# A change to a kernel

A Trainium2 kernel in raw Bass. Each change is traced through the code before it is run; then its result is given, and at the end why.

## The inputs

From the reference program:

~~~python
D_MODEL = 1024
BATCH = 1
SEQ = 256
DEPTH = 2
GRID_W = 64
CTX_LEN = 256
N_MIXERS = 2
HEAD_DIM = 64
NORM_EPS = 1e-6
ATTN_SCALE = HEAD_DIM ** -0.5
A_HEADS = 16
A_KV_HEADS = 4
A_GROUP = A_HEADS // A_KV_HEADS
A_WIDTH = A_HEADS * HEAD_DIM
A_KV_WIDTH = A_KV_HEADS * HEAD_DIM
A_IN = 2 * A_WIDTH + 2 * A_KV_WIDTH
ROPE_THETA = 10000.0
ROPE_AXIS_DIM = HEAD_DIM // 2
ROPE_HALF = ROPE_AXIS_DIM // 2
Q_BLOCK = 128
B_HEADS = 16
B_WIDTH = B_HEADS * HEAD_DIM
B_IN = 4 * B_WIDTH
WIN_R = 8
WIN_C = 16
N_A_LAYERS = (DEPTH + N_MIXERS - 1) // N_MIXERS
N_B_LAYERS = DEPTH // N_MIXERS
N_HEADS = 16
HEAD_DIM_2 = D_MODEL // N_HEADS
MOBA_BLOCK = 256
MOBA_TOPK = 3
N_BUCKETS = 32
MAX_DISTANCE = 128
D_FF = 2816
N_EXPERTS = 8
TOP_K = 2
D_FF_EXPERT = 3584
N_DENSE = (DEPTH + 1) // 2
N_MOE = DEPTH // 2
RMS_EPS = 1e-6
NEG_BIG = -1e30
_drawn_inputs = setup_inputs
def setup_inputs(seed=0):
    out = dict(first_inputs(seed))
    for name, value in second_inputs(seed + 1).items():
        if name != "x":
            out[name + "_2"] = value
    return out
def setup_inputs(seed=0):
    import zlib
    import numpy as np
    out = dict(_drawn_inputs(seed))
    spreads = {}
    factors = {'norm_g': 8.0,
     'a_q_norm_g': 4.456,
     'a_k_norm_g': 8.0,
     'b_rpb': 34.095,
     'final_norm_2': 7.937}
    for name, (base, spread) in spreads.items():
        noise = np.random.default_rng([zlib.crc32(name.encode()), seed]).standard_normal(out[name].shape)
        drawn = base * np.exp(spread * noise) if base else spread * noise
        out[name] = __import__('jax').numpy.asarray(drawn.astype(out[name].dtype))
    for name, factor in factors.items():
        out[name] = (out[name] * factor).astype(out[name].dtype)
    return out
~~~

## The kernel

This version passes the check below. Parts that the changes do not touch are left out, as marked.

~~~python
from contextlib import ExitStack
import numpy as np
import concourse.bass as bass
from concourse import mybir
ALU = mybir.AluOpType
ACT = mybir.ActivationFunctionType
AX = mybir.AxisListType
F32 = mybir.dt.float32
F32R = mybir.dt.float32r
I32 = mybir.dt.int32
U32 = mybir.dt.uint32
P = 128
D = 1024
CH = D // P
TOK = 256
TT = TOK // P
# ... lines 17 to 24 left out
EXP, FE = 8, 3584
# ... lines 26 to 28 left out
MODS = [(0, (0, 2)), (0, (1, 3)), (0, (4, 5)), (1, (0, 2)), (1, (1, 3)), (1, (4, 5))]
# ... lines 30 to 33 left out
TILE = 32
WIDE, NARROW = 3, 2
RANK_AT = [0, 4, 1, 2, 5, 3, 6, 7]
FIRST_VISITS = [WIDE, NARROW, WIDE, WIDE, NARROW, WIDE]
WIDE_RANKS = 4
SLOTS = WIDE * TILE
MORE = NARROW * TILE
MAXOVER = 6
VISITS = EXP + MAXOVER
# ... lines 43 to 50 left out
V_NORM, V_BMOD, V_MIX, V_FFN, V_C, V_FINAL = 0, 16, 64, 80, 96, 112
NVEC = 120
def shape_constants():
    f = np.float32
    tok = np.arange(TOK)
    inv = f(10000.0) ** (-np.arange(0, 32, 2, dtype=f) / f(32))
    ang = np.stack([(tok // GRID_W).astype(f)[:, None] * inv, (tok % GRID_W).astype(f)[:, None] * inv], 1)
# ... lines 58 to 66 left out
    keep = np.concatenate([np.eye(P), near, strict, np.where(strict > 0, 0.0, NEG)], 1).astype(f)
# ... lines 68 to 74 left out
    thresholds = np.repeat(SLOTS + MORE * np.arange(OVERS), EXP)
    row = np.concatenate([np.arange(P), tie, thresholds, np.tile(e, OVERS), RANK_AT])[None, :]
    route = np.concatenate([(q < k).astype(f), np.broadcast_to(row, (P, row.shape[1])).astype(f)], 1)
    spread = (np.arange(P)[:, None] % 32 == np.arange(4)[None, :]).astype(f)
    return keep, once, onehot, np.ascontiguousarray(route), np.ascontiguousarray(spread)
R_TIE = 2 * P
R_FROM = R_TIE + EXP
R_EXPERT = R_FROM + OVERS * EXP
R_RANK = R_EXPERT + OVERS * EXP
R_END = R_RANK + EXP
# ... lines 85 to 91 stand in the diff
    ff1, ff3, ff2 = A["w1_2"][0], A["w3_2"][0], A["w2_2"][0]
    router = A["router_2"][0]
    units, at, unit_at = [], {}, {}
    def one_unit(name, w, cb, half):
        at.setdefault(name, len(units))
        unit_at[name, cb, half] = len(units)
        rows, cols = slice(half * 512, half * 512 + 512), slice(cb * 512, cb * 512 + 512)
        units.append((w[rows, cols].rearrange("(c p) n -> p c n", p=P), 4))
# ... lines 100 to 130 left out
    def columns_by_half(name, w):
        at[name] = len(units)
        for half in range(2):
            for cb in range(2):
                unit_at[name, cb, half] = len(units)
                rows, cols = slice(half * 512, half * 512 + 512), slice(cb * 512, cb * 512 + 512)
                units.append((w[rows, cols].rearrange("(c p) n -> p c n", p=P), 4))
# ... lines 138 to 142 left out
    def ff_unit(kind, j):
        ff_at[kind, j] = len(units)
        if kind == 2:
            units.append((ff2[j * 256:(j + 1) * 256, :].rearrange("(c p) n -> p c n", p=P), 2))
        else:
            w = ff1 if kind == 1 else ff3
# ... lines 149 to 168 left out
    for name in ("mod0", "a_in", "a_out", "b_in", "b_out", "qkv0", "o0", "ff", "qkv1", "o1"):
# ... lines 170 to 179 left out
        if name == "ff":
            for j in range(HF):
                for kind in (1, 3):
                    group_engine.append("dve")
                    used_by[ff_at[kind, j]] = ("group_product_ready", len(group_engine))
# ... lines 185 to 252 left out
    with top:
        semaphores = {}
        def sem(name):
            if name not in semaphores:
                semaphores[name] = top.enter_context(nc.semaphore(name))
            return semaphores[name]
        def sb(name, shape, dt=F32, ctx=top):
            return ctx.enter_context(nc.sbuf_tensor(name, shape, dt))
        bank = [top.enter_context(nc.psum_tensor(f"bank{i}", [P, 512], F32)) for i in range(8)]
        xs = sb("xs", [P, 2 * TT, D])
# ... lines 263 to 266 left out
        eye = ident[:, 0:P]
# ... lines 268 to 273 left out
        diag = sb("diag", [P, 2 * TT, P])
        root_row = diag[:, TT:2 * TT, :].rearrange("p t n -> p (t n)")
        gate_b = sb("gate_b", [P, 2, D])
        route = sb("route", [P, R_END])
# ... lines 278 to 320 left out
        v_b = sb("v_b", [P, 2 * TT, D], F32, lay_b)
# ... lines 322 to 330 left out
        v_2 = sb("v_2", [P, TT, D], F32, lay_2)
# ... lines 332 to 342 left out
        act_f = sb("act_f", [P, WIDE, 512])
        xe = sb("xe", [P, CH, SLOTS])
        act_s = sb("act_s", [P, WIDE, 512])
        act_t = sb("act_t", [P, WIDE * FE // 4])
        y_row = sb("y_row", [P, WIDE, D // 4])
        pick = sb("pick", [P, TT, SLOTS])
        pick_g = sb("pick_g", [P, TT, WIDE * P])
        pick_gt = sb("pick_gt", [P, WIDE, TOK])
        current = sb("current", [P, 6])
        visits = sb("visits", [P, VISITS + 1, 6])
        logit = sb("logit", [P, TT, EXP])
        best = sb("best", [P, TT, EXP])
        best_i = sb("best_i", [P, TT, EXP], U32)
# ... lines 356 to 370 left out
        base_tmp = sb("base_tmp", [P, EXP, 6, EXP])
        over_hot = sb("over_hot", [P, MAXOVER, OVERS * EXP])
        over_of = sb("over_of", [P, MAXOVER, EXP])
        over_base = sb("over_base", [P, MAXOVER])
# ... lines 375 to 387 stand in the diff
            return act_t[:, (2 * t + half) * 512:(2 * t + half + 1) * 512]
        def ring_slot(n):
            s = n % RING
            if s < 3:
# ... lines 392 to 397 left out
        visit_units = [(kind, p, c) for p in range(2) for kind in (1, 3) for c in range(CH)]
# ... lines 399 to 409 left out
        def turned_hidden(p, q, t):
            first, width = PASSES[p]
            g, k = divmod(q, width // P)
            c = WIDE * PASSES[0][1] * p + t * width + k * P + g * TILE
            return act_t[:, c:c + TILE]
# ... lines 415 to 419 left out
        def hidden_place(p, t):
            width = PASSES[p][1]
            c = WIDE * PASSES[0][1] * p + t * width
            return act_t[:, c:c + width]
        def result_bank(t, last=False):
# ... lines 425 to 503 left out
                   "diag": {st: norm_tiles[st] for st in whole}}
# ... lines 505 to 552 left out
        rows_turned = [q for q in range(len(MODS)) if MODS[q][1] != (4, 5)]
# ... lines 554 to 580 left out
        def _(sp):
# ... lines 582 to 612 left out
            def load_expert_unit(n, e):
                kind, p, c = visit_units[n]
# ... lines 615 to 627 left out
            for n in range(NS):
                if n == 2:
                    for tokens, src in ((slice(0, TT), A["x"]), (slice(TT, 2 * TT), A["ctx"])):
                        sp.dma_start(xs[:, tokens, :], src[0].rearrange("(t p) d -> p t d", p=P)).then_inc(sem("x_landed"), 16)
# ... lines 632 to 662 left out
            sp.wait_ge(sem("routed"), 1)
            last_visit = sp.value_load(ids[0:1, 15:16], min_val=EXP - 1, max_val=VISITS - 1)
# ... lines 665 to 670 left out
            for t in range(TT):
                sp.dma_start(out[0, t * P:(t + 1) * P, :], xs[:, TT + t, :]).then_inc(sem("stored"), 16)
            sp.wait_ge(sem("stored"), 16 * TT)
        @block.scalar
        def _(act):
# ... lines 676 to 679 left out
            rows = [(V_C, A["c"].rearrange("l (c p) -> (l c) p", p=P)),
# ... lines 681 to 695 left out
            def split(upto):
                while state["split"] < min(upto, NS):
# ... lines 698 to 704 left out
                    nc.scalar.activation(w_hi[:, split_slot(m), :], raw_unit(m), ACT.Copy).then_inc(hi_ready, 1)
# ... lines 706 to 713 left out
            nc.scalar.activation(prob[0:HEADS, 0, 0:TOK], bank[7][0:HEADS, 0:TOK], ACT.Copy).then_inc(sem("t5_copied"), 1)
# ... lines 715 to 717 left out
            def keep_mod_row(q):
                l, blocks = MODS[q]
                wait_used(act, unit_at[f"mod{l}", blocks[1], 1])
                if q in rows_turned[1:]:
                    act.wait_ge(sem("mod_turned"), rows_turned.index(q))
                if q == 5:
                    act.wait_ge(sem("gate_spread"), 4)
                nc.scalar.activation(mod_row_of(q)[:], mod_bank(q)[:], ACT.Copy).then_inc(sem("mod_row_ready"), 1)
# ... lines 726 to 732 left out
            def norm(st, tiles, x_done, read_before, midway=None):
# ... lines 734 to 738 left out
                for c in range(CH):
# ... lines 740 to 754 left out
                    nc.scalar.activation(h_hi[:, c, 0:tiles * P], work[:, c % 2, 0:tiles * P], ACT.Copy).then_inc(stage_sem["h_hi"], 1)
            def late_norm(st, read_before):
# ... lines 757 to 760 left out
                for c in range(CH):
                    act.wait_ge(*reached(st, "transposed", c + 1))
                    nc.scalar.activation(h_hi[:, c, 0:TOK], late_turned(c), ACT.Copy, scale=late_gain(st, c)).then_inc(stage_sem["h_hi"], 1)
# ... lines 764 to 781 left out
            def attention_by_two(st):
                plan = plans[st]
                ends, n = group_ends(st), len(plan)
                for j in range(n // 2 + 6):
# ... lines 786 to 796 left out
                    for u in (2 * j - 4, 2 * j - 3):
# ... lines 798 to 802 left out
                        nc.scalar.activation(prob_t_slot(u), bank[T_BANK[st][u % 2]][:], ACT.Copy).then_inc(stage_sem["prob_t"], 1)
                    u = 2 * (j - 5) + 1
                    if u in ends:
                        p = ends[u]
                        act.wait_ge(*reached(st, "gated", p + 1))
                        nc.scalar.activation(attended(0, st, p), gated_half(p), ACT.Copy).then_inc(stage_sem["out_hi"], 1)
            def attention_b(evac):
                plan = plans["b"]
                for j in range(B_ROUNDS + 3):
# ... lines 812 to 814 left out
                    for u, i in ((2 * j - 2, 2 * j), (2 * j - 1, 2 * j + 1)):
                        if 0 <= u < len(plan):
# ... lines 817 to 819 left out
                            nc.scalar.activation(prob_t_slot(u), bank[T_BANK["b"][0]][:], ACT.Copy).then_inc(stage_sem["prob_t"], 1)
# ... lines 821 to 827 left out
                    if j % 2 and 0 <= (j - 3) // 2 < PAIRS:
                        p = (j - 3) // 2
                        act.wait_ge(*reached("b", "gated", p + 1))
                        nc.scalar.activation(attended(0, "b", p), gated_half(p), ACT.Copy).then_inc(stage_sem["out_hi"], 1)
            def attention_filled(st, evac):
# ... lines 833 to 838 left out
                for j in range(PAIRS + 3):
# ... lines 840 to 860 left out
                    if 0 <= j - 2 < PAIRS:
                        act.wait_ge(*reached(st, "gated", j - 1))
                        nc.scalar.activation(attended(0, st, j - 2), gated_half(j - 2), ACT.Copy).then_inc(stage_sem["out_hi"], 1)
# ... lines 864 to 898 left out
            def turn_a(cb):
                mods("a_in", cb)
                if 1 <= cb <= 3:
                    for tt in range(4):
# ... lines 903 to 906 left out
                        if cb - 1 < 2:
                            last = nc.scalar.activation(q_a[:, (cb - 1) * 4:cb * 4, cols], src, ACT.Copy, scale=HD ** -0.5)
                        else:
                            last = nc.scalar.activation(k_a[:, :, cols], src, ACT.Copy)
# ... lines 911 to 921 left out
            def evac_b(cb, i, b):
                c = cb % 2 * 4 + i
                if cb < 2:
                    return nc.scalar.activation(q_b[:, c, :].rearrange("p (t n) -> p t n", t=TT), flipped(b),
                                                ACT.Copy, scale=HD ** -0.5)
                if cb < 4:
                    return nc.scalar.activation(k_b[:, c, :], b[:], ACT.Copy)
                if cb < 6:
                    return nc.scalar.activation(v_b[:, i, (cb - 4) * 512:(cb - 3) * 512], b[:], ACT.Copy)
# ... lines 931 to 936 left out
            row_squares("f1", lambda t: xs[:, t, :], late_x("n2", 1), 0)
            row_squares("n2", lambda t: work[:, 2 * t:2 * t + 2, :].rearrange("p a n -> p (a n)"), (sem("f1_gained"), 2), 2)
            def evac_v(st):
                def evac(cb, i, b):
                    act.wait_ge(*reached(st, "diag", TT))
                    return nc.scalar.activation(v_2[:, i, (cb - 4) * 512:(cb - 3) * 512], b[:], ACT.Copy, scale=late_root(st)[:, i:i + 1])
# ... lines 943 to 951 left out
            row_squares("n3", lambda t: xs[:, t, :], late_x("n3", 1), 0)
            g0 = group_at["ff"]
            def copy_low(g):
# ... lines 955 to 957 left out
                for i, b in enumerate(ff_banks(g)):
                    ins = nc.scalar.activation(ff_low(g, i), b[:, TOK:2 * TOK], ACT.Copy)
                ins.then_inc(sem("ff_low_copied"), 1)
            for j in range(HF):
# ... lines 962 to 970 left out
                nc.scalar.activation(hid_hi[:, j % 2, :], hid_f[:, j % 2, :], ACT.Copy).then_inc(sem("ff_hid_hi"), 1)
# ... lines 972 to 974 left out
            row_squares("n4", lambda t: xs[:, t, :], late_x("n4", 1), 0)
# ... lines 976 to 978 left out
            def squares(st, tiles, x_done, scratch):
                for t in range(tiles):
# ... lines 981 to 983 left out
                    nc.scalar.activation(scratch(t), xs[:, t, :], ACT.Square, accum_out=stat[:, t:t + 1]).then_inc(stage_sem["squares"], 1)
            for n, (half, t) in enumerate(((0, 0), (0, 1), (1, 0))):
                act.wait_ge(sem("n5_turned"), n + 1)
                nc.scalar.activation(turned_token(t, half), bank[4 + 2 * t + half][:], ACT.Copy).then_inc(sem("n5_turned_kept"), 1)
# ... lines 988 to 993 left out
            act.wait_ge(sem("n5_h_ready"), TT)
            for t in range(TT):
                nc.scalar.activation(xs[:, TT + t, :], xs[:, TT + t, :], ACT.Copy, scale=stat[:, 8 + t:9 + t]).then_inc(sem("n5_h_ready"), 1)
            for b in (0, 2):
                act.wait_ge(sem("first_x_gathered"), b + 1)
                for c in (2 * b, 2 * b + 1):
# ... lines 1000 to 1006 stand in the diff
                    for t in range(groups):
                        ins = nc.scalar.activation(act_s[:, t, 0:width], bank[t][:, 0:width], ACT.Silu)
                    ins.then_inc(sem("act_s_ready"), 1)
                def turned(p):
                    width = PASSES[p][1]
                    act.wait_ge(sem("x_turned"), v * 2 + p + 1)
                    for t in range(groups):
                        ins = nc.scalar.activation(hidden_place(p, t), bank[3 + t][:, 0:width], ACT.Copy)
                    ins.then_inc(sem("act_t_ready"), 1)
                silu(0)
                turned(0)
                silu(1)
                turned(1)
                act.wait_ge(sem("pick_turned"), v + 1)
                for t in range(picked):
# ... lines 1022 to 1030 stand in the diff
                else:
                    for t in range(groups):
# ... lines 1033 to 1045 stand in the diff
            nc.scalar.activation(xs[:, TT, :], xs[:, 0, :], ACT.Copy, scale=stat[:, 8:9]).then_inc(sem("y_done"), 1)
        @block.vector
        def _(dve):
            state = {"split": 0}
            last_count = {}
            def then(ins, name):
                last_count[name] = last_count.get(name, 0) + 1
                ins.then_inc(sem(name), 1)
                dve.wait_ge(sem(name), last_count[name])
# ... lines 1055 to 1075 left out
            nc.vector.tensor_copy(future[:, 0:P], eye)
# ... lines 1077 to 1093 left out
            def add_mod_bias(q):
                l, blocks = MODS[q]
                dve.wait_ge(sem("mod_turned"), rows_turned.index(q) + 1)
# ... lines 1097 to 1112 left out
            def roots(st, tiles):
                dve.wait_ge(*reached(st, "squares", tiles))
                v, r = stat[:, 4:4 + tiles], stat[:, 8:8 + tiles]
                nc.vector.tensor_scalar(v, stat[:, 0:tiles], 1.0 / D, EPS, ALU.mult, ALU.add).then_inc(stage_sem["mean"], 1)
                dve.wait_ge(*reached(st, "root", 1))
                return r
            def norm_diag(st, tiles):
                r = roots(st, tiles)
                for t in range(tiles):
                    nc.vector.tensor_scalar(diag[:, t, :], eye, r[:, t:t + 1], None, ALU.mult).then_inc(stage_sem["diag"], 1)
# ... lines 1123 to 1127 left out
            def late_diag(st):
                for t in range(TT):
                    nc.vector.tensor_scalar(diag[:, t, :], eye, late_root(st)[:, t:t + 1], None, ALU.mult).then_inc(stage_sem["diag"], 1)
# ... lines 1131 to 1237 left out
            def attention_b(gate):
                plan = plans["b"]
                for j in range(B_ROUNDS + 3):
                    if j < B_ROUNDS:
                        for i in (2 * j, 2 * j + 1):
# ... lines 1243 to 1251 left out
                            nc.vector.tensor_reduce(negmax[:, i % 4, 0:1], s[:], AX.X, ALU.max, negate=True).then_inc(stage_sem["negmax"], 1)
# ... lines 1253 to 1380 left out
            for cb in range(5):
# ... lines 1382 to 1390 left out
                for tt in range(4):
# ... lines 1392 to 1398 left out
                    then(nc.vector.tensor_tensor(sq, src, src, ALU.mult), "dve_step")
                    ss, v, r = stat[:, 0:heads], stat[:, 8:8 + heads], qk_root[:, 0:heads]
                    per_head = lambda ap: ap.rearrange("p (h d) -> p h d", d=HD)
                    then(nc.vector.tensor_reduce(ss, per_head(sq), AX.X, ALU.add), "dve_step")
# ... lines 1403 to 1410 left out
                    kind = 0 if cb < 2 else 1
# ... lines 1412 to 1456 left out
            for t in range(TT):
                nc.vector.tensor_tensor(gained(t), xs[:, t, :], gate_b[:, 1, :], ALU.mult).then_inc(sem("f1_gained"), 1)
# ... lines 1459 to 1461 left out
            then(nc.vector.scalar_tensor_tensor(stat[:, 6:8], stat[:, 2:4], 1.0 / D, r, ALU.mult, ALU.mult), "dve_step")
            then(nc.vector.tensor_tensor(stat[:, 6:8], stat[:, 6:8], r, ALU.mult), "dve_step")
            nc.vector.tensor_scalar(stat[:, 6:8], stat[:, 6:8], EPS, None, ALU.add).then_inc(stage_sem["mean"], 1)
            dve.wait_ge(*reached("n2", "root", 1))
            then(nc.vector.tensor_tensor(late_root("n2"), stat[:, 10:12], r, ALU.mult), "dve_step")
# ... lines 1467 to 1469 left out
            for pos in range(2):
                for i in range(4):
                    evacuate_qk("qkv0", pos, i, False)
                if pos == 0:
                    split(at["qkv0"] + 6)
                    dve.wait_ge(sem("f1_gained"), 2)
                    for t in range(TT):
                        nc.vector.tensor_scalar(xs[:, t, :], gained(t), r[:, t:t + 1], None, ALU.mult).then_inc(sem("f1_x_done"), 1)
# ... lines 1478 to 1523 left out
            for half in range(2):
                for t in range(TT):
# ... lines 1526 to 1529 left out
                    x = xs[:, t, half * 512:(half + 1) * 512]
# ... lines 1531 to 1540 left out
                if pos == 0:
                    split(at["qkv1"] + 6)
            def unflip_copy(p, b, o):
                unflip = lambda ap: ap.rearrange("p (t n) -> p t n", t=TT)
                return nc.vector.tensor_copy(unflip(o), unflip(b[:, 0:TOK])[:, :, ::-1])
# ... lines 1546 to 1554 stand in the diff
            split(NS)
            residual("o1", "o1", 2, None)
            dve.wait_ge(*x_done_in("o1"))
            def link(ins):
                then(ins, "dve_step")
            count = route[:, P:P + EXP]
# ... lines 1561 to 1566 left out
            nc.vector.tensor_tensor(xs[:, TT, :], xs[:, 0, :], gate_b[:, 0, :], ALU.mult).then_inc(sem("n5_h_ready"), 1)
            dve.wait_ge(*reached("n5", "squares", TT))
            nc.vector.tensor_scalar(stat[:, 4:4 + TT], stat[:, 0:TT], 1.0 / D, EPS, ALU.mult, ALU.add).then_inc(stage_sem["mean"], 1)
            nc.vector.tensor_tensor(xs[:, TT + 1, :], xs[:, 1, :], gate_b[:, 0, :], ALU.mult).then_inc(sem("n5_h_ready"), 1)
# ... lines 1571 to 1590 left out
            slot_number = route[:, P:P + SLOTS]
            for t in range(TT):
                ins = nc.vector.tensor_scalar(pick[:, t, :], slot_number, facts[:, t, 0:1], current[:, t:t + 1], ALU.is_equal, ALU.mult)
            ins.then_inc(sem("pick_ready"), 1)
            for b in (1, 3):
                dve.wait_ge(sem("first_x_gathered"), b + 1)
                for c in (2 * b, 2 * b + 1):
                    ins = nc.vector.tensor_scalar(xe[:, c, :], bank[FIRST_BANKS[b]][:, c % 2 * SLOTS:(c % 2 + 1) * SLOTS], expert_gain(c), None,
                                                  ALU.mult)
            ins.then_inc(sem("xe_ready_dve"), 1)
# ... lines 1601 to 1606 left out
            link(nc.vector.scalar_tensor_tensor(key[:], amount[:], float(EXP), route[:, R_TIE:R_TIE + EXP], ALU.mult, ALU.add))
            link(nc.vector.tensor_tensor(rank_tmp[:], by_rank(key[:]), key[:].unsqueeze(2).broadcast_to([P, EXP, EXP]), ALU.is_gt))
            link(nc.vector.tensor_reduce(rank[:], rank_tmp[:], AX.X, ALU.add))
            link(nc.vector.tensor_scalar(key[:], rank[:], float(WIDE_RANKS) - 0.5, float(MORE - SLOTS), ALU.is_gt, ALU.mult))
            link(nc.vector.tensor_tensor(over_from[:], by_over(key[:]), route[:, R_FROM:R_EXPERT].rearrange("p (k e) -> p k e", k=OVERS), ALU.add))
# ... lines 1612 to 1617 left out
            link(nc.vector.tensor_tensor(over_tmp[:], over_hot[:], by_extra(route[:, R_EXPERT:R_RANK]), ALU.mult))
            link(nc.vector.tensor_reduce(ids_f[:, EXP:VISITS], over_tmp[:], AX.X, ALU.add))
            link(nc.vector.tensor_tensor(base_hot[:], by_rank(rank[:]), route[:, R_RANK:R_END].unsqueeze(2).broadcast_to([P, EXP, EXP]),
                                         ALU.is_equal))
            link(nc.vector.tensor_tensor(rank_tmp[:], base_hot[:], by_rank(count), ALU.mult))
            link(nc.vector.tensor_reduce(ids_f[:, 0:EXP], rank_tmp[:], AX.X, ALU.add))
            link(nc.vector.tensor_scalar(ids_f[:, 15:16], over_upto[:, OVERS - 1, EXP - 1:EXP], float(EXP - 1), None, ALU.add))
            nc.vector.tensor_copy(ids[:], ids_f[:]).then_inc(sem("routed"), 1)
            link(nc.vector.tensor_tensor(over_tmp[:], over_hot[:], by_extra(flat(over_from[:])), ALU.mult))
            link(nc.vector.tensor_reduce(over_base[:], over_tmp[:], AX.X, ALU.add))
            link(nc.vector.tensor_reduce(over_of[:], over_hot[:].rearrange("p i (k e) -> p i e k", k=OVERS), AX.X, ALU.add))
# ... lines 1629 to 1631 left out
            link(nc.vector.tensor_reduce(visits[:, 0:EXP, :], base_tmp[:], AX.X, ALU.add))
            link(nc.vector.tensor_tensor(base_tmp[:, 0:MAXOVER], over_of[:].unsqueeze(2).broadcast_to([P, MAXOVER, 6, EXP]),
                                         facts[:].unsqueeze(1).broadcast_to([P, MAXOVER, 6, EXP]), ALU.mult))
            link(nc.vector.tensor_reduce(visits[:, EXP:VISITS, :], base_tmp[:, 0:MAXOVER], AX.X, ALU.add))
            link(nc.vector.tensor_tensor(visits[:, EXP:VISITS, 0:TT], visits[:, EXP:VISITS, 0:TT],
                                         over_base[:].unsqueeze(2).broadcast_to([P, MAXOVER, TT]), ALU.subtract))
            def picks(v):
                nc.vector.tensor_scalar(current[:], visits[:, bass.ds(v, 1), :].rearrange("p a q -> p (a q)"), 0.0, None, ALU.add)\
                  .then_inc(sem("current_ready"), 1)
                dve.wait_ge(sem("current_ready"), v)
                for t in range(TT):
# ... lines 1643 to 1649 stand in the diff
                    dve.wait_ge(sem("act_s_ready"), v * 2 + p + 1)
                    for t in range(groups):
                        ins = nc.vector.tensor_tensor(act_f[:, t, 0:width], act_s[:, t, 0:width], bank[3 + t][:, 0:width], ALU.mult)
                    ins.then_inc(sem("act_f_ready"), 1)
                if not isinstance(v, int) or v:
                    dve.wait_ge(sem("y_combined"), v)
                    for b in range(4):
                        x = xs[:, 0:TT, b * TOK:(b + 1) * TOK]
                        y = bank[COMBINE_BANKS[b]][:, 0:TT * TOK].rearrange("p (t n) -> p t n", t=TT)
                        nc.vector.tensor_tensor(x, x, y, ALU.add).then_inc(sem("y_added"), 1)
                gated(0)
                now = current if not isinstance(v, int) or v else visits[:, 0, :]
                for t in range(TT):
                    dst = pick_g[:, t, 0:picked * P].rearrange("p (a b s) -> p a b s", a=picked, b=4)
                    own = slot_number if groups == WIDE else narrow_number
                    src = own[:, 0:picked * TILE].rearrange("p (a s) -> p a s", a=picked).unsqueeze(2)
                    ins = nc.vector.tensor_scalar(dst, src.broadcast_to([P, picked, 4, TILE]), now[:, t:t + 1], now[:, 4 + t:5 + t],
                                                  ALU.is_equal, ALU.mult)
                ins.then_inc(sem("pick_g_ready"), 1)
# ... lines 1669 to 1680 stand in the diff
                    nc.vector.tensor_copy(y_row[:, t, :], result_bank(t, True)).then_inc(sem("last_y_ready_dve"), 1)
                for t in range(TT):
                    for b in range(4):
                        dve.wait_ge(sem("x_combined"), 4 * t + b + 1)
# ... lines 1685 to 1697 stand in the diff
                nc.vector.tensor_tensor(xs[:, t, :], xs[:, t, :], gate_b[:, 1, :], ALU.mult).then_inc(sem("y_gained"), 1)
            gain_row(0)
            dve.wait_ge(*reached("n6", "squares", TT))
            nc.vector.tensor_scalar(stat[:, 4:4 + TT], stat[:, 0:TT], 1.0 / D, EPS, ALU.mult, ALU.add).then_inc(stage_sem["mean"], 1)
            gain_row(1)
            dve.wait_ge(*reached("n6", "root", 1))
            dve.wait_ge(sem("y_gained"), 2)
            nc.vector.tensor_scalar(xs[:, TT + 1, :], xs[:, 1, :], stat[:, 9:10], None, ALU.mult).then_inc(sem("y_done"), 1)
        @block.gpsimd
        def _(pool):
# ... lines 1708 to 1719 left out
            for w in range(2):
                pool.dma_start(gate_b[:, w, :], bass.AP(A["b_mod"].tensor, 2 * D, [[0, P], [1, D]])).then_inc(sem("gate_bias_landed"), 16)
            pool.wait_ge(sem("a_x_done"), 8)
            pool.dma_start(gate_b[:, 0, :], bass.AP(A["b_mod"].tensor, 5 * D, [[0, P], [1, D]])).then_inc(sem("gate_bias_1_landed"), 16)
            pool.dma_start(gate_b[:, 1, :], bass.AP(A["final_norm_g"].tensor, 0, [[0, P], [1, D]]))\
# ... lines 1725 to 1737 left out
            pool.dma_start(gate_b[:, 0, :], bass.AP(A["ffn_norm_2"].tensor, D, [[0, P], [1, D]])).then_inc(sem("ffn_gain_landed"), 16)
            pool.dma_start(gate_b[:, 1, :], bass.AP(A["final_norm_2"].tensor, 0, [[0, P], [1, D]])).then_inc(sem("last_gain_landed"), 16)
            pool.dma_start(route[:], A["route"]).then_inc(sem("route_landed"), 16)
            pool.dma_start(router_w[:], router.rearrange("(c p) e -> p c e", p=P)).then_inc(sem("route_landed"), 16)
            root("n5", TT)
            def step(ins):
                ins.then_inc(sem("pool_step"), 1)
                gate_steps[0] += 1
                pool.wait_ge(sem("pool_step"), gate_steps[0])
# ... lines 1747 to 1749 left out
            step(nc.gpsimd.tensor_scalar(gates[:, :, 2], gates[:, :, 1], 1.0, None, ALU.add))
            step(nc.gpsimd.tensor_tensor(gates[:, :, 2], gates[:, :, 2], minus_one[:, 0:TT], ALU.pow))
            step(nc.gpsimd.tensor_tensor(gates[:, :, 3], gates[:, :, 1], gates[:, :, 2], ALU.mult))
            pool.wait_ge(sem("pick_ready"), 1)
            gate_of = lambda c: gates[:, :, c].unsqueeze(2).broadcast_to([P, TT, EXP])
# ... lines 1755 to 1776 stand in the diff
            def three(out_, a_hi, a_lo, b_hi, b_lo, start, stop):
                nc.tensor.matmul(out_, a_hi, b_hi, start=start, stop=False)
                nc.tensor.matmul(out_, a_hi, b_lo, start=False, stop=False)
                return nc.tensor.matmul(out_, a_lo, b_hi, start=False, stop=stop)
            pe.wait_ge(sem("vectors_landed"), 112)
            pe.wait_ge(sem("constants_landed"), 32)
            nc.tensor.transpose(bank[6][:, 0:NVEC], work[0:NVEC, 0, 0:P], eye[0:NVEC, 0:NVEC]).then_inc(sem("vec_turned"), 1)
# ... lines 1784 to 1816 left out
            def norm_chunks(st, tiles, chunks):
                for c in chunks:
# ... lines 1819 to 1826 left out
                    for t in range(tiles):
                        last = nc.tensor.matmul(bank[4 + c % 4][:, t * P:(t + 1) * P], xs[:, t, c * P:(c + 1) * P], diag[:, t, :],
                                                start=True, stop=True)
                    last.then_inc(stage_sem["transposed"], 1)
            def late_norm(st):
                for c in range(CH):
# ... lines 1833 to 1836 left out
                    for t in range(TT):
                        last = nc.tensor.transpose(late_turned(c)[:, t * P:(t + 1) * P], xs[:, t, c * P:(c + 1) * P], eye)
                    last.then_inc(stage_sem["transposed"], 1)
            def spread_root(st):
                pe.wait_ge(*reached(st, "diag", TT))
                pe.wait_ge(*reached(st, "h_lo", CH))
                for t in range(TT):
                    last = nc.tensor.matmul(bank[4][:, t * P:(t + 1) * P], ones[:, 0:P], diag[:, t, :], start=True, stop=True)
# ... lines 1845 to 1852 left out
            def half_group(name, pos, half, i, form, first=None, by_chunk=None):
# ... lines 1854 to 1863 left out
                for c in range(4):
# ... lines 1865 to 1868 left out
                    if form[0] == "rows":
# ... lines 1870 to 1924 left out
            def out_pair(st, p, cb):
# ... lines 1926 to 1935 left out
                for t in range(TT):
                    tok = slice(t * P, (t + 1) * P)
# ... lines 1938 to 2102 left out
            rows = lambda n: [("rows", t) for t in range(n)]
            cols = lambda n: [("cols", i, n) for i in range(4)]
            pe.wait_ge(*reached("n0", "diag", 4))
# ... lines 2106 to 2148 left out
            pe.wait_ge(*reached("n1", "diag", 4))
# ... lines 2150 to 2159 left out
            linear("b_in", 7, lambda pos: (cols(TOK), cols(TOK), cols(2 * TOK), cols(2 * TOK), cols(TOK), cols(TOK), rows(4))[pos],
# ... lines 2161 to 2168 left out
            def ff_out(j):
# ... lines 2170 to 2173 left out
                for half in range(2):
                    for t in range(TT):
                        for c in range(2):
                            tok = slice(c * TOK + t * P, c * TOK + (t + 1) * P)
                            n = slice(half * 512, (half + 1) * 512)
                            ins = three(bank[4 + 2 * t + half][:], hid_hi[:, j % 2, tok], hid_lo[:, j % 2, tok], hi[:, c, n], lo[:, c, n],
# ... lines 2180 to 2183 left out
            for j in range(HF):
                for kind in (1, 3):
                    m = ff_at[kind, j]
                    g = g0 + 2 * j + (kind == 3)
# ... lines 2188 to 2209 left out
            for half in range(2):
                who, n = emptied_by(group_at["o1"] + TT * (half + 1) - 1)
                pe.wait_ge(emptied[who], n)
                for t in range(TT):
                    for c in range(4):
                        cols = slice((4 * half + c) * P, (4 * half + c + 1) * P)
                        ins = nc.tensor.transpose(bank[4 + 2 * t + half][:, c * P:(c + 1) * P], xs[:, t, cols], eye)
# ... lines 2217 to 2228 left out
            before, every = route[:, 0:P], ones[:, 0:P]
# ... lines 2230 to 2234 left out
            def first_gather():
                pe.wait_ge(sem("pick_ready"), 1)
                for b in range(4):
                    for c in (2 * b, 2 * b + 1):
                        for t in range(TT):
                            ins = nc.tensor.matmul(bank[FIRST_BANKS[b]][:, c % 2 * SLOTS:(c % 2 + 1) * SLOTS], xs[:, t, c * P:(c + 1) * P], pick[:, t, :],
# ... lines 2241 to 2261 stand in the diff
                    for t in range(picked):
                        for tok in range(TT):
                            ins = nc.tensor.transpose(bank[t][:, tok * P:(tok + 1) * P], pick_g[:, tok, t * P:(t + 1) * P], eye)
                    ins.then_inc(sem("pick_turned"), 1)
                def turn(p):
                    pe.wait_ge(sem("act_f_ready"), v * 2 + p + 1)
                    for t in range(groups):
                        for k in range(PASSES[p][1] // P):
                            ins = nc.tensor.transpose(bank[3 + t][:, k * P:(k + 1) * P], act_f[:, t, hidden_columns(p, k)], eye)
                    ins.then_inc(sem("x_turned"), 1)
                def combine(before):
                    pe.wait_ge(sem("y_ready"), v)
                    for tok in range(TT):
                        for t in range(before):
                            for b in range(4):
                                part = slice(b * TILE, (b + 1) * TILE)
                                ins = nc.tensor.matmul(bank[COMBINE_BANKS[b]][:, tok * TOK:(tok + 1) * TOK],
                                                       pick_gt[part, t, tok * P:(tok + 1) * P], y_row[part, t, :],
                                                       start=tok == 0 and t == 0, stop=tok == TT - 1 and t == before - 1)
                    ins.then_inc(sem("y_combined"), 1)
                for n, (kind, p, c) in enumerate(visit_units):
                    if n == 2 and (not isinstance(v, int) or v):
                        combine(FIRST_VISITS[v - 1] if isinstance(v, int) else WIDE)
                    if n == CH and (not isinstance(v, int) or v):
# ... lines 2286 to 2298 stand in the diff
                        pe.wait_ge(sem("xe_ready_dve"), v + 1)
                    if (kind, p, c) == (1, 1, 0):
                        pe.wait_ge(sem("act_s_ready"), v * 2 + 1)
# ... lines 2302 to 2310 stand in the diff
                    if kind == 2:
                        for i, (q, local) in enumerate(hidden_chunks(p, c)):
                            for t in range(groups):
                                for b in range(4):
                                    ins = nc.tensor.matmul(result_bank(t, last)[b * TILE:(b + 1) * TILE, :], turned_hidden(p, local, t),
                                                           w[:, i * D + b * TOK:i * D + (b + 1) * TOK],
                                                           start=q == 0 and (last or t % 2 == 0), stop=q == FE // P - 1 and (last or t in (1, 2)))
                    else:
                        width = PASSES[p][1]
                        for t in range(groups):
                            for g in range(4):
                                ins = nc.tensor.matmul(bank[t if kind == 1 else 3 + t][g * TILE:(g + 1) * TILE, 0:width],
                                                       xe[:, c, t * TILE:(t + 1) * TILE], w[:, g * width:(g + 1) * width],
# ... lines 2324 to 2327 left out
                pe.wait_ge(sem("pick_gt_ready"), v + 1)
                pe.wait_ge(sem("last_y_ready_act"), 1)
                for tok in range(TT):
                    for t in range(groups):
                        if tok == 0 and t:
                            pe.wait_ge(sem("last_y_ready_dve"), t)
                        for b in range(4):
                            part = slice(b * TILE, (b + 1) * TILE)
                            ins = nc.tensor.matmul(bank[4 * tok + b][:, 0:TOK], pick_gt[part, t, tok * P:(tok + 1) * P], y_row[part, t, :],
                                                   start=t == 0, stop=t == groups - 1)
# ... lines 2338 to 2350 stand in the diff
def kernel(**inputs):
    import concourse.bacc as bacc
    from concourse.bass_utils import run_bass_kernel_spmd
    nc = bacc.Bacc("TRN2", target_bir_lowering=False, num_devices=1)
    arrays = {name: np.ascontiguousarray(inputs[name]) for name in INPUTS}
    arrays.update(zip(("keep", "once", "onehot", "route", "spread"), shape_constants()))
    A = {k: nc.dram_tensor("in_" + k, a.shape, mybir.dt.from_np(a.dtype), kind="ExternalInput").ap() for k, a in arrays.items()}
    out = nc.dram_tensor("out_0", (1, TOK, D), F32, kind="ExternalOutput").ap()
# ... lines 2359 to 2361 left out
~~~

## The check

Each version is built for the chip and then run in the instruction-level simulator with its race detector on. The run must end, and the outputs must be finite and agree with the reference within bounds. A version can fail by a data race, a semaphore race, a deadlock, NaN or inf, wrong values, a read of memory that it has not written, or a refusal by the build. The simulator fills memory that was never written with NaN and refuses most reads of bytes that still belong to an earlier tile.

## Change 1, to the kernel above

~~~diff
--- before.py
+++ after.py
@@ -85,7 +85,6 @@
 K_ID, K_NEAR, K_STRICT, K_NEGS, K_END = 0, 128, 192, 320, 448
 def build(nc, A, out):
     scratch = nc.dram_tensor("t5_rows", [HEADS, T5W], F32, kind="Internal").ap()
-    token_rows = nc.dram_tensor("token_rows", [TOK, D], F32, kind="Internal").ap()
     a_w_in, a_w_out = A["a_w_in"][0], A["a_w_out"][0]
     b_w_in, b_w_out = A["b_w_in"][0], A["b_w_out"][0]
     w_mod, w_qkv, w_o = A["w_mod"], A["w_qkv_2"], A["w_o_2"]
@@ -375,13 +374,18 @@
         over_tmp = sb("over_tmp", [P, MAXOVER, OVERS * EXP])
         ids_f = sb("ids_f", [P, 16])
         ids = sb("ids", [P, 16], I32)
-        slot_token = sb("slot_token", [P, 8], U32)
-        token_id = diag[:, 0, 0:TT]
-        slot_row = xs[:, TT, :]
+        token_h = xs[:, TT:2 * TT, :]
         narrow_number = ident[:, K_NEGS:K_NEGS + SLOTS]
         sb("gap_before_ring_t", [P, 1622])
         ring_t = sb("ring_t", [P, 3, UW])
         FIRST_BANKS = (6, 7, 2, 5)
+        def picked_rows(t):
+            return act_s[:, t, 0:TOK]
+        def turned_rows(t):
+            return bank[t // 2][:, t % 2 * TOK:(t % 2 + 1) * TOK]
+        def keep_turned_rows(t):
+            return (xe[:, :, t * TILE:(t + 1) * TILE].rearrange("p (b k) s -> p b k s", b=4),
+                    turned_rows(t).rearrange("p (k b s) -> p b k s", k=2, b=4))
         def expert_gain(c):
             return vec_t[:, V_FFN + CH + c:V_FFN + CH + c + 1]
         def turned_token(t, half):
@@ -1000,7 +1004,8 @@
                     last = nc.scalar.activation(xe[:, c, :], bank[FIRST_BANKS[b]][:, c % 2 * SLOTS:(c % 2 + 1) * SLOTS], ACT.Copy,
                                                 scale=expert_gain(c))
             last.then_inc(sem("xe_ready_act"), 1)
-            def visit(v, groups, last, picked):
+            def visit(v, groups, following, picked):
+                last = following == 0
                 def silu(p):
                     width = PASSES[p][1]
                     act.wait_ge(x_used, v * NV + 2 * CH * p + CH)
@@ -1022,9 +1027,13 @@
                     ins = nc.scalar.activation(pick_gt[:, t, :], bank[t][:, 0:TOK], ACT.Copy)
                 ins.then_inc(sem("pick_gt_ready"), 1)
                 if not last:
-                    act.wait_ge(sem("x_gathered"), v * 2 + 1)
-                    nc.scalar.activation(xe[:, 0:4, :].rearrange("p c s -> p (c s)"), bank[0][:, 0:4 * SLOTS], ACT.Copy)\
-                      .then_inc(sem("xe_ready_act"), 1)
+                    act.wait_ge(sem("rows_picked"), v + 1)
+                    act.wait_ge(sem("act_f_ready"), v * 2 + 2)
+                    for t in range(following):
+                        ins = nc.scalar.activation(picked_rows(t), bank[t][:, 0:TOK], ACT.Copy)
+                    ins.then_inc(sem("rows_kept"), 1)
+                    act.wait_ge(sem("rows_turned"), v + 1)
+                    nc.scalar.activation(*keep_turned_rows(0), ACT.Copy).then_inc(sem("xe_ready_act"), 1)
                 act.wait_ge(x_used, v * NV + NV)
                 if last:
                     nc.scalar.activation(y_row[:, 0, :], result_bank(0, True), ACT.Copy).then_inc(sem("last_y_ready_act"), 1)
@@ -1033,13 +1042,13 @@
                         ins = nc.scalar.activation(y_row[:, t, :], result_bank(t), ACT.Copy)
                     ins.then_inc(sem("y_ready"), 1)
             for v, groups in enumerate(FIRST_VISITS):
-                visit(v, groups, False, groups)
+                visit(v, groups, (FIRST_VISITS + [NARROW])[v + 1], groups)
             act.wait_ge(sem("routed"), 1)
             last_visit = act.value_load(ids[0:1, 15:16], min_val=EXP - 1, max_val=VISITS - 1)
             with act.Fori(len(FIRST_VISITS), last_visit) as v:
-                visit(v, NARROW, False, WIDE)
+                visit(v, NARROW, NARROW, WIDE)
             with act.Fori(last_visit, last_visit + 1) as v:
-                visit(v, NARROW, True, NARROW)
+                visit(v, NARROW, 0, NARROW)
             squares("n6", TT, lambda t: (sem("x_added"), 4 * t + 4), lambda t: xs[:, TT + t, :])
             act.wait_ge(sem("y_gained"), 1)
             act.wait_ge(*reached("n6", "root", 1))
@@ -1546,9 +1555,6 @@
             dve.wait_ge(sem("route_landed"), 32)
             then(nc.vector.tensor_scalar(narrow_number, route[:, P:P + SLOTS], float(MORE), -1e4, ALU.is_ge, ALU.mult), "dve_step")
             then(nc.vector.tensor_tensor(narrow_number, narrow_number, route[:, P:P + SLOTS], ALU.add), "dve_step")
-            then(nc.vector.tensor_tensor(diag[:, 1, :], eye, route[:, P:2 * P], ALU.mult), "dve_step")
-            then(nc.vector.tensor_reduce(token_id[:, 0:1], diag[:, 1, :], AX.X, ALU.add), "dve_step")
-            nc.vector.tensor_scalar(token_id[:, 1:2], token_id[:, 0:1], float(P), None, ALU.add).then_inc(sem("token_id_ready"), 1)
             nc.vector.tensor_tensor(router_w[:], router_w[:], vec_t[:, V_FFN + CH:V_FFN + 2 * CH].unsqueeze(2).broadcast_to([P, CH, EXP]),
                                     ALU.mult).then_inc(sem("router_ready"), 1)
             attention_filled("m", unflip_copy)
@@ -1643,7 +1649,8 @@
                     ins = nc.vector.tensor_scalar(pick[:, t, :], slot_number, current[:, t:t + 1], current[:, 2 + t:3 + t],
                                                   ALU.is_equal, ALU.mult)
                 ins.then_inc(sem("pick_ready"), 1)
-            def visit(v, groups, last, picked):
+            def visit(v, groups, following, picked):
+                last = following == 0
                 def gated(p):
                     width = PASSES[p][1]
                     dve.wait_ge(x_used, v * NV + 2 * CH * (p + 1))
@@ -1669,12 +1676,12 @@
                 if not last:
                     dve.wait_ge(sem("pick_g_ready"), v + 1)
                     picks(v + 1)
-                    dve.wait_ge(sem("slot_token_summed"), v + 1)
-                    nc.vector.tensor_copy(slot_token[0:SLOTS, 0:1], bank[7][0:SLOTS, TOK:TOK + 1]).then_inc(sem("slot_token_ready"), 1)
                 gated(1)
                 if not last:
-                    dve.wait_ge(sem("x_gathered"), v * 2 + 2)
-                    nc.vector.tensor_copy(xe[:, 4:8, :].rearrange("p c s -> p (c s)"), bank[1][:, 0:4 * SLOTS]).then_inc(sem("xe_ready_dve"), 1)
+                    dve.wait_ge(sem("rows_turned"), v + 1)
+                    for t in range(1, following):
+                        ins = nc.vector.tensor_copy(*keep_turned_rows(t))
+                    ins.then_inc(sem("xe_ready_dve"), 1)
                     return
                 dve.wait_ge(x_used, v * NV + NV)
                 for t in range(1, groups):
@@ -1685,13 +1692,13 @@
                         x = xs[:, t, b * TOK:(b + 1) * TOK]
                         nc.vector.tensor_tensor(x, x, bank[4 * t + b][:, 0:TOK], ALU.add).then_inc(sem("x_added"), 1)
             for v, groups in enumerate(FIRST_VISITS):
-                visit(v, groups, False, groups)
+                visit(v, groups, (FIRST_VISITS + [NARROW])[v + 1], groups)
             dve.wait_ge(sem("routed"), 1)
             last_visit = dve.value_load(ids[0:1, 15:16], min_val=EXP - 1, max_val=VISITS - 1)
             with dve.Fori(len(FIRST_VISITS), last_visit) as v:
-                visit(v, NARROW, False, WIDE)
+                visit(v, NARROW, NARROW, WIDE)
             with dve.Fori(last_visit, last_visit + 1) as v:
-                visit(v, NARROW, True, NARROW)
+                visit(v, NARROW, 0, NARROW)
             dve.wait_ge(sem("last_gain_landed"), 16)
             def gain_row(t):
                 dve.wait_ge(*reached("n6", "squares", t + 1))
@@ -1755,22 +1762,6 @@
             step(nc.gpsimd.tensor_tensor(facts[:, 4:6, :], hot[:, :, 0, :], gate_of(2), ALU.mult))
             step(nc.gpsimd.tensor_tensor(hot_gate[:], hot[:, :, 1, :], gate_of(3), ALU.mult))
             nc.gpsimd.tensor_tensor(facts[:, 4:6, :], facts[:, 4:6, :], hot_gate[:], ALU.add).then_inc(sem("gates_ready"), 1)
-            pool.wait_ge(sem("n5_h_ready"), 2 * TT)
-            for t in range(TT):
-                pool.dma_start(token_rows[t * P:(t + 1) * P, :], xs[:, TT + t, :]).then_inc(sem("token_rows_stored"), 16)
-            pool.wait_ge(sem("token_rows_stored"), 16 * TT)
-            def visit(v, groups):
-                rows = groups * TILE
-                pool.wait_ge(sem("slot_token_ready"), v + 1)
-                pool.nop().then_inc(sem("pool_step"), 1)
-                pool.indirect_dma_start(slot_row[0:rows, :], None, token_rows, bass.IndirectOffsetOnAxis(ap=slot_token[0:rows, 0:1], axis=0))\
-                    .then_inc(sem("slot_row_landed"), 16)
-            for v in range(len(FIRST_VISITS)):
-                visit(v, (FIRST_VISITS + [NARROW])[v + 1])
-            pool.wait_ge(sem("routed"), 1)
-            last_visit = pool.value_load(ids[0:1, 15:16], min_val=EXP - 1, max_val=VISITS - 1)
-            with pool.Fori(len(FIRST_VISITS), last_visit) as v:
-                visit(v, NARROW)
             root("n6", TT)
         @block.tensor
         def _(pe):
@@ -2241,21 +2232,25 @@
                                                    start=t == 0, stop=t == TT - 1)
                     ins.then_inc(sem("first_x_gathered"), 1)
             first_gather()
-            def visit(v, groups, last, picked):
-                def next_tokens():
+            def visit(v, groups, following, picked):
+                last = following == 0
+                def pick_rows():
                     pe.wait_ge(sem("pick_ready"), v + 2)
-                    for t in range(TT):
-                        ins = nc.tensor.matmul(bank[7][0:SLOTS, TOK:TOK + 1], pick[:, t, :], token_id[:, t:t + 1], start=t == 0, stop=t == TT - 1)
-                    ins.then_inc(sem("slot_token_summed"), 1)
+                    pe.wait_ge(sem("pick_gt_ready"), v + 1)
+                    if isinstance(v, int) and v == 0:
+                        pe.wait_ge(sem("n5_h_ready"), 2 * TT)
+                    for t in range(following):
+                        for tok in range(TT):
+                            for b in range(4):
+                                ins = nc.tensor.matmul(bank[t][b * TILE:(b + 1) * TILE, 0:TOK], pick[:, tok, t * TILE:(t + 1) * TILE],
+                                                       token_h[:, tok, b * TOK:(b + 1) * TOK], start=tok == 0, stop=tok == TT - 1)
+                    ins.then_inc(sem("rows_picked"), 1)
                 def turn_rows():
-                    pe.wait_ge(sem("slot_row_landed"), v * 16 + 16)
-                    pe.wait_ge(sem("pick_gt_ready"), v + 1)
-                    for b in range(2):
-                        for c in range(4):
-                            k = 4 * b + c
-                            ins = nc.tensor.transpose(bank[b][:, c * SLOTS:(c + 1) * SLOTS], slot_row[0:SLOTS, k * P:(k + 1) * P],
-                                                      eye[0:SLOTS, 0:SLOTS])
-                        ins.then_inc(sem("x_gathered"), 1)
+                    pe.wait_ge(sem("rows_kept"), v + 1)
+                    for t in range(following):
+                        for k in range(2):
+                            ins = nc.tensor.transpose(turned_rows(t)[:, k * P:(k + 1) * P], picked_rows(t)[:, k * P:(k + 1) * P], eye)
+                    ins.then_inc(sem("rows_turned"), 1)
                 def turn_picks():
                     pe.wait_ge(sem("pick_g_ready"), v + 1)
                     pe.wait_ge(sem("act_s_ready"), v * 2 + 2)
@@ -2286,13 +2281,13 @@
                         pe.wait_ge(sem("y_added"), v * 4)
                     if n == 2 * CH + 3:
                         turn(0)
-                    if n == 2 * CH + 5 and not last:
-                        next_tokens()
                     if n == 4 * CH + 3:
                         turn(1)
                     if n == 4 * CH + 5:
                         turn_picks()
                     if n == 5 * CH + 2 and not last:
+                        pick_rows()
+                    if n == 5 * CH + 4 and not last:
                         turn_rows()
                     if (kind, p, c) == (1, 0, 0):
                         pe.wait_ge(sem("xe_ready_act"), v + 1)
@@ -2302,9 +2297,6 @@
                     if (kind, p, c) == (3, 1, 0):
                         pe.wait_ge(sem("act_t_ready"), v * 2 + 1)
                     if kind == 2 and c == 0:
-                        if p == 0:
-                            if not last:
-                                pe.wait_ge(sem("slot_token_ready"), v + 1)
                         pe.wait_ge(sem("act_t_ready"), v * 2 + p + 1)
                     pe.wait_ge(x_landed[n % RING], v * (16 * NV // RING) + 16 * (n // RING + 1 + (n % RING < NFIRST)))
                     w = ring_slot(n)
@@ -2338,13 +2330,13 @@
                             if t == groups - 1:
                                 ins.then_inc(sem("x_combined"), 1)
             for v, groups in enumerate(FIRST_VISITS):
-                visit(v, groups, False, groups)
+                visit(v, groups, (FIRST_VISITS + [NARROW])[v + 1], groups)
             pe.wait_ge(sem("routed"), 1)
             last_visit = pe.value_load(ids[0:1, 15:16], min_val=EXP - 1, max_val=VISITS - 1)
             with pe.Fori(len(FIRST_VISITS), last_visit) as v:
-                visit(v, NARROW, False, WIDE)
+                visit(v, NARROW, NARROW, WIDE)
             with pe.Fori(last_visit, last_visit + 1) as v:
-                visit(v, NARROW, True, NARROW)
+                visit(v, NARROW, 0, NARROW)
 INPUTS = ["x", "c", "ctx", "c_ctx", "norm_g", "w_mod", "b_mod", "a_w_in", "a_q_norm_g", "a_k_norm_g", "a_w_out", "b_w_in",
           "b_rpb", "b_w_out", "final_norm_g", "w_qkv_2", "w_o_2", "mixer_norm_2", "ffn_norm_2", "rel_bias_2", "w1_2", "w3_2",
           "w2_2", "router_2", "e_w1_2", "e_w3_2", "e_w2_2", "final_norm_2"]
~~~

### Trace

1. The hunks in order.
- Line 88: the DRAM tensor `token_rows` goes.
- Lines 375-387: `slot_token`, `token_id` and `slot_row` go. New: `token_h = xs[:, 2:4, :]`, `picked_rows(t)` in `act_s[:, t, 0:256]`, `turned_rows(t)` in `bank[t // 2]` at column `t % 2 * 256`, and the pair `keep_turned_rows(t)`.
- ACT: `visit` takes `following`. It waits `rows_picked` and `act_f_ready`, copies banks 0..following-1 to `act_s`, raises `rows_kept`, waits `rows_turned`, and writes tile 0 of `xe`.
- DVE: `token_id` goes, the `slot_token` copy goes, and it writes tiles 1..following-1 of `xe`.
- Pool: the store to DRAM and all indirect loads go.
- PE: `pick_rows` runs at n=42, `turn_rows` at n=44, and the `slot_token_ready` wait goes.

2. Arithmetic of the gather. `pick_rows` writes `bank[t][b*32:(b+1)*32, 0:256]` from a stationary operand of 32 columns and `token_h[:, tok, b*256:...]`. Partition b*32+s holds slot s, feature b*256+n. Each b is its own quadrant, so `start=tok == 0` clears only that quadrant's bits in the bank. The Trainium skill's PSUM page gives the zero region as bank × quadrants written. No group's partial sum is lost.

3. Layout of the turn. Each transpose covers 128 columns k, so partition p, column k*128+b*32+s holds feature b*256+k*128+p of slot s. The destination splits the chunk as `(b k)`, c=2b+k, which is the same feature. Source columns are `(k b s)`, 2·4·32=256. The values match, and both access patterns have three free dimensions. Unit steps inside and fp32 everywhere: legal for ACT and DVE.

4. Is `token_h` ready and left intact? DVE raises `n5_h_ready` twice and ACT twice after scaling; PE waits `2 * TT` = 4 at v=0. The former overwriter of `xs[:, TT, :]`, the indirect load, is gone. The next printed writer is the `n6` squares scratch, behind `x_added`. Closed on the printed lines.

5. Does `act_s` still hold data that is needed? ACT waits `act_f_ready` at v*2+2, raised by `gated(1)`, its last reader. The next `silu(0)` waits `x_used` of the next visit, raised by PE matmuls issued after the transposes; PE matmuls complete in order. Closed.

6. Is `pick` overwritten too early? The removed `slot_token_summed` wait used to order DVE's next `picks` behind PE's read. At v=0, `picks(1)` follows DVE's own wait for `first_x_gathered` 4. Afterwards DVE waits `rows_turned` at v+1 before leaving a visit, and PE raises that after `pick_rows`. Replaced.

7. Banks at n=42. `turn_picks` filled banks 0..picked-1; ACT emptied them before `pick_gt_ready` v+1, which `pick_rows` waits for. Kind-2 results cannot sit in banks 0-2 or 3-5, as `turn_picks` and `turn(1)` write there among the kind-2 units. At n=44 `rows_kept` says ACT has read every bank t, so writing banks 0 and 1 again is ordered.

8. Does PE use `xe` before DVE's tiles arrive? DVE now writes all chunks of tiles 1 and up, so chunk 0 needs it too. The diff's hunk ends at old line 2298 with the `xe_ready_act` wait, and line 2299, `pe.wait_ge(sem("xe_ready_dve"), v + 1)`, stands at the same indentation under `(1, 0, 0)`. Both waits are met before any use. Counts: 1 from the first gather plus one per visit. `range(1, following)` is never empty, since following is 2 or 3.

9. Cycle check, v=0 (following 2). DVE: `gated(0)`, `pick_g`, `picks(1)` gives `pick_ready` 2, then `gated(1)`. PE at n=42 has `pick_ready` 2 and `pick_gt_ready` 1; ACT gets `rows_picked` 1, then `act_f_ready` 2; PE at n=44 gets `rows_kept` 1 and raises `rows_turned` 1. A middle visit, v=2 (following 2), repeats it with `pick_ready` 4. The final visit has following 0 and skips everything. No cycle.

10. Removed signal: `token_id_ready` loses its only printed increment. No printed line waits for it; whether an omitted one does cannot be seen. Pool's bare `pool_step` increments go as well, and no printed wait counted them.

11. Who reads bank 0 after `rows_turned`? ACT: `act.wait_ge(sem("rows_turned"), v + 1)`, then a copy from `turned_rows(0)` = `bank[0][:, 0:256]`. DVE: the same wait and value, then t=1 from `turned_rows(1)` = `bank[0][:, 256:512]`. Is there anything that orders the two? ACT's copy raises `xe_ready_act`, on which DVE does not wait; DVE's raises `xe_ready_dve`, on which ACT does not wait. `gated(1)` precedes DVE's wait, and ACT had already waited for its result, so both engines stand at one semaphore and start together.

12. Disjoint columns do not help. The PSUM page says two engines on one bank × quadrant collide, reads against reads included, ScalarE-read with VectorE-read and disjoint columns among the cases, and that colliding readers mostly get wrong data. Both copies span all 128 partitions, so all four quadrants meet. The removed code gave ACT bank 0 and DVE bank 1; the new `t // 2` puts tiles 0 and 1 in one bank. With following 3, tile 2 is in bank 1 and harmless, but tile 1 still collides. It occurs in every visit that has a successor, v=0 first.

13. Weighing. Values, counts and buffer reuse hold on the printed lines. The unordered pair of reads on bank 0 is met at the end of visit 0, on every schedule. The doubt is whether the detector counts two reads of a bank as a conflict; the unseen `token_id_ready` waiter is a lesser doubt. The forecast is a PSUM bank conflict between ACT and DVE.

Verdict before the run: it fails with a data race (chance of passing: 36 in 100).

### Result

The version failed with a data race.

~~~text
PsumBankConflict: PSUM bank conflict (core 0): Activation READ(bank0) and the earlier DVE READ(bank0) both use PSUM bank 0, partitions 0-31, and nothing orders them: the earlier instruction is DVE instruction #1043 and engine Activation is only synchronized with DVE instructions through #1042.
Prior Instruction I-5030 : DVE TensorCopy wait:S[rows_turned]>=1 out=[dt.float32@xe_set+32:[[768, 128], [96, 8], [1, 32]]] in=[dt.float32@bank0_set+256:[[512, 128], [32, 4], [128, 2], [1, 32]]]  update:S[xe_ready_dve]++1
Current Instruction I-2526 : ACT Activation wait:S[rows_turned]>=1 out=[dt.float32@xe_set:[[768, 128], [96, 8], [1, 32]]] in=[dt.float32@bank0_set:[[512, 128], [32, 4], [128, 2], [1, 32]], 0, 1, 0] func=ActivationFunctionType.Copy  update:S[xe_ready_act]++1
~~~

## Trying a fix

Steps 11 and 12 found it: Activation I-2526 and DVE I-5030 both wait only for `rows_turned` >= 1 and read bank 0, columns 0 and +256, unordered. Giving `turned_rows` one bank per tile separates every tile, at the single place that defines writer and readers alike.

~~~diff
--- before.py
+++ after.py
@@ -383,5 +383,5 @@
             return act_s[:, t, 0:TOK]
         def turned_rows(t):
-            return bank[t // 2][:, t % 2 * TOK:(t % 2 + 1) * TOK]
+            return bank[t][:, 0:TOK]
         def keep_turned_rows(t):
             return (xe[:, :, t * TILE:(t + 1) * TILE].rearrange("p (b k) s -> p b k s", b=4),
~~~

ACT then reads bank 0 and DVE banks 1 and 2. `pick_rows` already wrote banks 0 to following-1, and `rows_kept` comes after ACT emptied all of them, so the transposes add no bank. The next visit's first matmuls wait for both `xe_ready` semaphores. Counts and values stay. What remains is a fault hidden behind the first, such as an unseen waiter for `token_id_ready` or an unseen use of bank 2 when a wide visit follows a narrow one. Chance of passing: 85 in 100.

The patched version passed the check.

The run confirms that one bank per tile removes the conflict and that the whole patched version ends with right values in the simulator; the patched version was not run on a chip. The patch cures the fault and adds no wait. It gives up no overlap and no part of the change; it only spreads the turned rows over one bank more: bank 1 when `following` is 2, bank 2 when it is 3. No other printed place needs mending.

## Why change 1 failed

The deciding rule stands in the Trainium skill's PSUM page: two engines may not use one bank and quadrant unordered, reads included. Before the change the lines were safe by placement, since ACT read `bank[0]` and DVE read `bank[1]`. On a chip, where the copies overlap, the page measured `PSUM_COLLISION` and mostly wrong data for ScalarE reads against VectorE reads. The failing version was not run on a chip.

The trace in hindsight. The forecast was right. Steps 11 and 12 decided it, naming the pair, the bank and the rule that reads collide too.

Step 9 is false at "v=2 (following 2)": `FIRST_VISITS` is 3, 2, 3, 3, 2, 3, so v = 2 has following 3. The cycle argument does not depend on it.

Step 7 rested on the left-out body of `result_bank`, inferred from when `turn_picks` and `turn(1)` write.

The failing result settles step 13's first doubt: the checker does count two reads of one bank. The patched version's pass settles the lesser one: in the simulator no unseen line is left stuck on `token_id_ready`. It also shows that the gather's layout and counts hold.

To carry over. When a change repacks PSUM tiles that two engines access with nothing to order them, such as two copies released by the same semaphore, work out the bank and the 32-partition quadrants of each engine's tile: disjoint columns of one bank in a shared quadrant still conflict, read against read included. An order between the two accesses, another bank or another quadrant avoids it.
